# A change to a kernel

A Trainium2 kernel in raw Bass. Each change is traced through the code before it is run; then its result is given, and at the end why.

## The inputs

From the reference program:

~~~python
D_MODEL = 1024
BATCH = 1
SEQ = 256
DEPTH = 2
HEAD_DIM = 64
Q_BLOCK = 128
A_HEADS = 4
A_QK = A_HEADS * 2 * HEAD_DIM
A_V = A_HEADS * 2 * HEAD_DIM
B_HEADS = 8
B_W = B_HEADS * HEAD_DIM
GRID_W = 64
NA_ROWS_MAX = 8
NA_COLS = 16
C_HEADS = 8
C_W = C_HEADS * HEAD_DIM
C_CONFIGS = ((128, 1), (512, 4), (2048, 16))
T5_BUCKETS = 32
T5_MAX_DIST = 1024
T5_HEADS = A_HEADS + C_HEADS
D_FF = 2816
N_BRANCH = 3
IN_SPLITS = [A_QK, A_QK, A_V, B_W, B_W, B_W, C_W, C_W, C_W]
IN_COLS = sum(IN_SPLITS) + N_BRANCH * D_MODEL
EPS = 1e-6
kernel_name = "hybrid_gated_diff_na_dilated_encoder"
_drawn_inputs = setup_inputs
def setup_inputs(seed: int = 0) -> dict:
    key = jax.random.key(seed)
    ks = jax.random.split(key, 26)
    nrm = lambda k, shape, s: jax.random.normal(k, shape, jnp.float32) * s
    gain = lambda k, shape: 1.0 + 0.05 * jax.random.normal(k, shape, jnp.float32)
    D = D_MODEL
    return {
        "x": nrm(ks[0], (BATCH, SEQ, D), 1.0),
        "g_ff1": gain(ks[1], (DEPTH, D)),
        "w1_ff1": nrm(ks[2], (DEPTH, D, D_FF), D ** -0.5),
        "w3_ff1": nrm(ks[3], (DEPTH, D, D_FF), D ** -0.5),
        "w2_ff1": nrm(ks[4], (DEPTH, D_FF, D), D_FF ** -0.5),
        "g_mix": gain(ks[5], (DEPTH, D)),
        "w_in": nrm(ks[6], (DEPTH, D, IN_COLS), D ** -0.5),
        "lam_q1": nrm(ks[7], (DEPTH, HEAD_DIM), 0.1),
        "lam_k1": nrm(ks[8], (DEPTH, HEAD_DIM), 0.1),
        "lam_q2": nrm(ks[9], (DEPTH, HEAD_DIM), 0.1),
        "lam_k2": nrm(ks[10], (DEPTH, HEAD_DIM), 0.1),
        "subln_g": gain(ks[11], (DEPTH, 2 * HEAD_DIM)),
        "na_rpb": nrm(ks[12], (DEPTH, B_HEADS, 2 * NA_ROWS_MAX - 1, 2 * NA_COLS - 1), 0.5),
        "t5_table": nrm(ks[13], (T5_BUCKETS, T5_HEADS), 0.5),
        "w_br_a": nrm(ks[14], (DEPTH, A_V, D), A_V ** -0.5),
        "w_br_b": nrm(ks[15], (DEPTH, B_W, D), B_W ** -0.5),
        "w_br_c": nrm(ks[16], (DEPTH, C_W, D), C_W ** -0.5),
        "w_o": nrm(ks[17], (DEPTH, D, D), D ** -0.5),
        "g_ff2": gain(ks[18], (DEPTH, D)),
        "w1_ff2": nrm(ks[19], (DEPTH, D, D_FF), D ** -0.5),
        "w3_ff2": nrm(ks[20], (DEPTH, D, D_FF), D ** -0.5),
        "w2_ff2": nrm(ks[21], (DEPTH, D_FF, D), D_FF ** -0.5),
        "g_final": gain(ks[22], (D,)),
    }
def setup_inputs(seed=0):
    import zlib
    import numpy as np
    out = dict(_drawn_inputs(seed))
    spreads = {}
    factors = {'lam_q2': 5.341}
    for name, (base, spread) in spreads.items():
        noise = np.random.default_rng([zlib.crc32(name.encode()), seed]).standard_normal(out[name].shape)
        drawn = base * np.exp(spread * noise) if base else spread * noise
        out[name] = __import__('jax').numpy.asarray(drawn.astype(out[name].dtype))
    for name, factor in factors.items():
        out[name] = (out[name] * factor).astype(out[name].dtype)
    return out
~~~

## The kernel

This version passes the check below. Parts that the changes do not touch are left out, as marked.

~~~python
from contextlib import ExitStack
import math
import concourse.bass as bass
from concourse import mybir
F32 = mybir.dt.float32
F32R = mybir.dt.float32r
ALU = mybir.AluOpType
ACT = mybir.ActivationFunctionType
P = 128
D = 1024
S = 256
DEPTH = 2
DFF = 2816
TILES = S // P
KC = D // P
FC = 256
CHUNKS = DFF // FC
DH = 64
HEADS_W = 512
BLK = HEADS_W // P
A_HEADS, B_HEADS, C_HEADS = 4, 8, 8
GRID_W, NA_COLS, NA_ROWS = 64, 16, 8
EPS = 1e-6
BIG = 1e30
BC, BB, BA = 0, 1, 2
UCOLS = 2048
SLOTS = 3
CREDIT = 3
# ... lines 29 to 31 left out
U_QKV = 3 * CHUNKS
# ... lines 33 to 38 left out
UNITS = U_FFN2 + 3 * CHUNKS
PASSED_OVER = (U_MIX + 3, U_MIX + 12)
assert (UNITS + len(PASSED_OVER)) % SLOTS == 0
PAIRS = 12
# ... lines 43 to 45 left out
GRID_H = S // GRID_W
assert (UNITS - U_WO - 1) % SLOTS == 0 and U_MIX % SLOTS == 0
RPB_ROWS, RPB_PITCH = TILES * GRID_H, 128
# ... lines 49 to 52 left out
def slot_of(u):
    u %= UNITS
    return (u + sum(u >= p for p in PASSED_OVER)) % SLOTS
# ... lines 56 to 61 left out
PER_SLOT = [sum(slot_of(u) == s for u in range(UNITS)) for s in range(SLOTS)]
# ... lines 63 to 66 left out
def build(nc, x_in, stream, params_in, lam_in, g_final, t5_table, rpb, c_ident, c_mask, c_onehot, c_lncount, out):
    with ExitStack() as ctx:
        def sb(name, shape, dt=F32):
            return ctx.enter_context(nc.sbuf_tensor(name, shape, dt))
        def sem(name):
            return ctx.enter_context(nc.semaphore(name))
        raw = sb("raw", [P, SLOTS, UCOLS])
        whi = sb("whi", [P, SLOTS, UCOLS], F32R)
        wlo = sb("wlo", [P, SLOTS, UCOLS], F32R)
        x = sb("x", [P, TILES, D])
        xT = sb("xT", [P, KC, 2, S], F32R)
        xTh, xTl = xT[:, :, 0, :], xT[:, :, 1, :]
# ... lines 79 to 90 left out
        qkT = sb("qkT", [P, 3, 2, BLK, S])
# ... lines 92 to 98 left out
        pTh = sb("pTh", [P, 2, TILES, S], F32R)
# ... lines 100 to 113 left out
        rstd = sb("rstd", [P, 3, TILES])
# ... lines 115 to 130 left out
        bank = [ctx.enter_context(nc.psum_tensor(f"bank{i}", [P, 512], F32)) for i in range(8)]
        t5_rows = nc.dram_tensor("t5_rows", [T5_HEADS, 512], F32, kind="Internal").ap()
        masked = nc.dram_tensor("masked", [DEPTH * BLK, P, 2 * TILES * S], F32, kind="Internal").ap()
        raw_landed = [sem(f"raw_landed{s}") for s in range(SLOTS)]
        x_landed = [sem(f"x_landed{q}") for q in range(4)]
        piece_landed = [sem(f"piece_landed{k}") for k in range(9)]
        piece_hi, piece_split, warm_set = map(sem, ("piece_hi", "piece_split", "warm_set"))
        tail_done, tail_x, tail_square, tail_mean, tail_rstd, x_times_g, out0_ready, out1_early, out1_late = map(
            sem, ("tail_done", "tail_x", "tail_square", "tail_mean", "tail_rstd", "x_times_g", "out0_ready", "out1_early", "out1_late"))
        ident_landed, params_landed, const_landed, mask_landed, lam_landed, t5_stored, gfin_landed, out_stored = map(
            sem, ("ident_landed", "params_landed", "const_landed", "mask_landed", "lam_landed", "t5_stored", "gfin_landed", "out_stored"))
        bias_landed = [sem(f"bias_landed{i}") for i in range(2)]
        masked_stored = sem("masked_stored")
        half_done, unit_used, quarter_turned, h_turned, scores_ready, probs_turned, pv_done, o_turned, t5_product, y_done, row_product = map(
            sem, ("half_done", "unit_used", "quarter_turned", "h_turned", "scores_ready", "probs_turned",
                  "pv_done", "o_turned", "t5_product", "y_done", "row_product"))
        hi_ready, quarter_hi, squared, silu_done, h_hi, v_out, gate_ready, exp_done, pT_hi, v_hi, o_hi, pair_hi = map(
            sem, ("hi_ready", "quarter_hi", "squared", "silu_done", "h_hi", "v_out", "gate_ready", "exp_done",
                  "pT_hi", "v_hi", "o_hi", "pair_hi"))
        (unit_split, quarter_ready, quarter_scaled, quarter_split, meansq_ready, pair_split, diag_ready, row_ready, gated, h_split, qk_ready, biased,
         rden_ready, mixed, normed, pT_split, v_split, o_ready, a_squared, a_mean, a_normed, o_split, branch_read,
         t5_biased, a_premix, branch_added) = map(
# ... lines 153 to 160 stand in the diff
            return l * UNITS + (u + 1) + i * SLOTS
        def n_quarter(l, inst, q):
            return l * 16 + (4 * inst + q + 1)
        def n_landed(l, u, i=0):
            s = slot_of(u)
            held = sum(slot_of(v) == s for v in range(u % UNITS + 1)) + (PER_SLOT[s] if u >= UNITS else 0)
            return (l * PER_SLOT[s] + i + held) * 16
# ... lines 168 to 177 left out
        def n_summed(l, f, c, blk):
            return c * BLK + ((2 * l + f) * (CHUNKS - 1) * BLK - BLK + blk + 1)
# ... lines 180 to 184 left out
            return l * 12 + (4 * b + 2 * n + t + 1)
        def n_bias(l, s):
            per = {BC: 2, BB: 1, BA: 1}
            return 16 * DEPTH * BLK + l * (16 * sum(per[q // 4] for q in range(s % 2, PAIRS, 2))) + 16 * sum(per[q // 4] for q in range(s % 2, s + 1, 2))
        def o_turns(b, half):
            return (bank[6] if (b == BA) == (half == 1) else bank[7])[:, :].rearrange("p (a b) -> p a b", a=2)
# ... lines 191 to 196 stand in the diff
            first = 2 if j > PAIRS + 2 and j % 2 else 0
            return [bank[first][:, :], bank[first + 1][:, :]]
        block = ctx.enter_context(nc.Block())
        @block.sync
        def _(sp):
            def load(l, u, i=0):
                if l * UNITS + u >= DEPTH * UNITS:
                    return
                sp.wait_ge(unit_split, n_unit(l, before_in_slot(u), i) + CREDIT)
                sp.dma_start(raw[:, slot_of(u), :], stream[l * UNITS + i * SLOTS + u, :, :]).then_inc(raw_landed[slot_of(u)], 16)
            def load_unmasked(j):
                l, blk, ring = j // BLK, j % BLK, j % 2
                if j >= 2:
                    sp.wait_ge(masked_stored, 16 * (j - 1))
                for half in range(2):
                    row = (half * B_HEADS + 2 * blk) * RPB_ROWS
                    src = bass.AP(rpb.tensor, row * RPB_PITCH, [[2 * B_HEADS * RPB_ROWS * RPB_PITCH, DEPTH], [1, GRID_W],
                                                                [RPB_PITCH, 2 * RPB_ROWS], [1, GRID_W]])
                    sp.dma_start(bias[64 * half:64 * half + 64, ring, :, :, :].rearrange("p m t (r c) -> p (m t r) c", c=GRID_W),
                                  src[l]).then_inc(bias_landed[ring], 16)
# ... lines 217 to 219 left out
            def load_bias(l, s):
                b, blk, ring = s // 4, s % 4, s % 2
                if b == BB:
                    sp.dma_start(bias[:, ring, :, :, :].rearrange("p m t k -> p (m t k)"), masked[l * BLK + blk, :, :]).then_inc(bias_landed[ring], 16)
                    return
                for m in range(1 if b == BA else 2):
                    head = blk if b == BA else A_HEADS + 2 * blk + m
                    src = bass.AP(t5_rows.tensor, head * 512, [[1, P], [P, TILES], [1, S]])
                    sp.dma_start(bias[:, ring, m, :, :], src).then_inc(bias_landed[ring], 16)
            def load_piece(u, k):
                cols = slice(k * 512, (k + 1) * 512)
                landed = raw_landed[slot_of(u)] if k == 3 else piece_landed[3 * u + k]
                sp.dma_start(raw[:, slot_of(u), cols], stream[u, :, cols]).then_inc(landed, 16)
# ... lines 233 to 245 left out
            for l in range(DEPTH):
# ... lines 247 to 255 left out
                sp.wait_ge(masked_stored, 16 * DEPTH * BLK)
# ... lines 257 to 269 left out
            sp.dma_start(out[0, P:S, 512:D], nat[:, 3, :]).then_inc(out_stored, 16)
            sp.wait_ge(out_stored, 48)
        @block.gpsimd
        def _(pool):
# ... lines 274 to 294 left out
            while width > 1:
                width //= 2
                pool.wait_ge(lam_step, step)
                dst = products[:, :, 0:width] if width > 1 else lam_dot[:, :].rearrange("p (a d) -> p a d", d=1)
# ... lines 299 to 334 left out
        def _(act):
# ... lines 336 to 350 left out
            def quarter(l, inst, q):
                t, n = q % 2, q // 2
                dst = xTh[:, 4 * n:4 * n + 4, t * P:(t + 1) * P]
                if inst == 2:
                    act.wait_ge(quarter_turned, n_quarter(l, inst, q))
                    src = bank[6 + q % 2][:, :]
                else:
                    act.wait_ge(quarter_scaled, n_scaled(l, inst, q))
                    src = nat[:, q, :]
# ... lines 360 to 383 left out
            def copy_halves(l, f, c, u, i):
                for blk in range(BLK):
                    if blk == 0:
                        act.wait_ge(half_done, n_unit(l, u, i))
                    if blk == 2:
                        act.wait_ge(unit_used, n_unit(l, u, i) + CREDIT)
                        act.wait_ge(h_split, n_chunk(l, f, c - 1))
                    part = slice(blk % 2 * S, (blk % 2 + 1) * S)
                    act.activation((h_flat if blk >= 2 else silu_flat)[:, part], bank[4 + blk][:, S:2 * S], ACT.Copy).then_inc(half_copied, 1)
            def later_silu(l, f, c):
                act.wait_ge(a_scaled, n_scaled_a(l, f, c))
                act.activation(silu_flat, silu_flat, ACT.Silu).then_inc(silu_done, 1)
            def load_constants():
# ... lines 397 to 399 left out
                act.dma_start(gate[:, 0, 0, 0:DEPTH * 4 * DH], bass.AP(lam_in.tensor, 0, [[0, P], [1, DEPTH * 4 * DH]])).then_inc(lam_landed, 16)
# ... lines 401 to 442 left out
            def pair_to_hi(l, s):
                if s % 4 == 0:
                    act.wait_ge(qk_ready, l * 12 + s + 4)
                if s:
                    act.wait_ge(scores_ready, l * 24 + 2 * s)
                act.activation(pairh[:, :, :], qkT[:, s // 4, :, s % 4, :], ACT.Copy).then_inc(pair_hi, 1)
# ... lines 449 to 453 left out
            for l in range(DEPTH):
                later_quarters(l, 0, U_FFN1 + 2)
                ffn(l, 0, U_FFN1, 0, 1)
                later_quarters(l, 1, U_QKV + 2)
                act.wait_ge(rstd_ready, n_norm(l, 1))
                def branch(b):
                    for p in range(3):
                        u = U_QKV + 2 * p
                        to_hi(l, u + 3, b * 2)
                        if p == 0:
                            for t in range(TILES):
                                if t == 0:
# ... lines 466 to 472 stand in the diff
                act.wait_ge(t5_stored, 16)
                pair_to_hi(l, 0)
                for b in (1, 2):
                    branch(b)
                act.activation(warm[:, :], factors[:, 0, :], ACT.Exp)
                for j in range(len(MIX) + 4):
                    u = U_MIX + j
                    kind, b, n, a = MIX[j] if j < len(MIX) else ("wo", 0, 0, 0)
                    if kind == "gate" and a == 1:
                        for t in range(TILES):
                            if t == 0:
                                act.wait_ge(half_done, n_unit(l, u))
                            else:
                                act.wait_ge(unit_used, n_unit(l, u) + CREDIT)
                            act.activation(gate[:, b % 2, t, n * 512:(n + 1) * 512], bank[t][:, :], ACT.Tanh,
                                           scale=rstd[:, 1, t:t + 1]).then_inc(gate_ready, 1)
                    if j < PAIRS - 1:
                        pair_to_hi(l, j + 1)
                    for inst, q in QUARTERS_AT.get(j, []):
                        quarter(l, inst, q)
                    due = split_at(u) if j < len(MIX) + 3 else []
                    for w in due[:1]:
                        to_hi(l, w)
                    if 1 <= j <= PAIRS:
                        for m in range(2 if j <= 8 else 1):
                            act.wait_ge(probs_turned, n_probs_turned(l, j - 1, m))
                            act.activation(pTh[:, m, :, :] if j <= 8 else pTa[:, :, :], bank[4 + m][:, :].rearrange("p (a b) -> p a b", a=2),
                                           ACT.Copy).then_inc(pT_hi, 1)
                    if 1 <= j <= 8:
                        if j > 1:
                            act.wait_ge(pv_done, l * 12 + j - 1)
                        act.activation(map_columns(vh[:, :, :]), v_of_pair(j - 1), ACT.Copy).then_inc(v_hi, 1)
                    if j < PAIRS:
                        if j >= 1:
                            act.wait_ge(probs_turned, n_probs_turned(l, j - 1, 0 if j - 1 >= 8 else 1))
                        for m in range(2):
                            act.wait_ge(biased, l * 24 + 2 * j + m + 1)
                            for t in range(TILES):
                                e = act.activation(probs[:, m, t, ::-1], sneg[:, m, t, :], ACT.Exp, scale=-1.0,
                                                   bias=negmax[:, m, t:t + 1], accum_out=den[:, m, t:t + 1])
                            e.then_inc(exp_done, 1)
                    for b2, half in OT_AT.get(j, []):
                        if b2 == BA:
                            act.wait_ge(o_turned, l * 2 + half + 1)
                        else:
                            act.wait_ge(pv_done, l * 12 + 4 * b2 + 2 * half + 2)
                        if b2 == BB:
                            act.wait_ge(unit_used, n_unit(l, U_MIX + 9) + CREDIT)
                        dst, src = o_parts(b2, half)[0], o_turns(b2, half)
                        act.activation(dst, src, ACT.Copy, **({"scale": params[:, l, SUBLN:SUBLN + 1]} if b2 == BA else {})).then_inc(o_hi, 1)
# ... lines 523 to 528 left out
            for k, (t, c0, width) in enumerate([(0, 0, 512), (0, 512, 512), (1, 0, 512), (1, 512, 256)]):
                act.wait_ge(tail_x, k + 1)
                act.activation((probs[:, 0], probs[:, 1], sneg[:, 0], sneg[:, 1])[k].rearrange("p a b -> p (a b)")[:, 0:width],
                               x[:, t, c0:c0 + width], ACT.Square, scale=D ** -0.5, accum_out=tail_sums[:, k:k + 1]).then_inc(tail_square, 1)
            act.wait_ge(x_times_g, 2)
            act.wait_ge(tail_rstd, 1)
            act.activation(nat[:, 0:2, :].rearrange("p a b -> p (a b)"), gate[:, 1, 0, :], ACT.Copy, scale=tail_scale[:, 0:1]).then_inc(out0_ready, 1)
            act.wait_ge(x_times_g, 3)
            act.wait_ge(tail_rstd, 2)
            act.activation(nat[:, 2, :], gate[:, 1, 1, 0:512], ACT.Copy, scale=tail_scale[:, 1:2]).then_inc(out1_early, 1)
            act.wait_ge(out1_early, 1)
            act.dma_start(out[0, P:S, 0:512], nat[:, 2, :]).then_inc(out_stored, 16)
        @block.tensor
        def _(pe):
            def three(dst, sh, sl, mh, ml, start, stop):
                pe.matmul(dst, sh, mh, start=start, stop=False)
                pe.matmul(dst, sh, ml, start=False, stop=False)
                return pe.matmul(dst, sl, mh, start=False, stop=stop)
            def opening_unit(u, k0, dst, start, stop, order, turn_at=None, turn=None):
                s, q0 = slot_of(u), k0 // 2
                split_waited, piece_waited = set(), set()
                for at, (k, t) in enumerate(order):
# ... lines 551 to 556 left out
                    if k not in piece_waited:
                        if k < 3:
                            pe.wait_ge(piece_hi, 3 * u + k + 1)
                        else:
                            pe.wait_ge(hi_ready, n_unit(0, u))
# ... lines 562 to 564 left out
                    if k not in piece_waited:
                        if k < 3:
                            pe.wait_ge(piece_split, 3 * u + k + 1)
                        else:
                            pe.wait_ge(unit_split, n_unit(0, u) + CREDIT)
                    last = pe.matmul(dst[t], sh, ml, start=False, stop=stop and k == 3)
                    if t not in split_waited:
                        pe.wait_ge(quarter_split, n_quarter(0, 0, q0 + t))
                        last = pe.matmul(dst[t], sl, mh, start=False, stop=stop and k == 3)
                    split_waited.add(t)
                    piece_waited.add(k)
                    if k == 3:
                        last.then_inc(half_done if t == 0 else unit_used, 1)
            def unit_rows(l, u, i, th, tl, k0, dst, start, stop, before=(None, None), mid=None, pieces=False):
                s = slot_of(u)
                if not pieces:
                    pe.wait_ge(unit_split, n_unit(l, u, i) + CREDIT)
                for t in range(TILES):
                    if t == 1 and mid:
                        mid()
                    if before[t]:
                        before[t]()
                    for k in range(4):
                        if pieces and t == 0:
                            if k < 3:
                                pe.wait_ge(piece_split, 3 * u + k + 1)
                            else:
                                pe.wait_ge(unit_split, n_unit(l, u, i) + CREDIT)
                        cols, w = slice(t * P, (t + 1) * P), slice(k * 512, (k + 1) * 512)
# ... lines 594 to 599 stand in the diff
                pe.wait_ge(quarter_ready, n_quarter(l, inst, q))
                if l == -1 or l == inst == 0:
                    pe.wait_ge(x_landed[q], 16)
                if q >= 2:
                    if inst == 2:
                        pe.wait_ge(quarter_split, n_quarter(l, inst, q - 2))
                    else:
                        pe.wait_ge(quarter_scaled, n_scaled(l, inst, q - 2))
                for k in range(4):
                    c = (4 * n + k) * P
                    last = pe.transpose(bank[6 + q % 2][:, k * P:(k + 1) * P], src[:, t, c:c + P], ident[:, :])
                last.then_inc(quarter_turned, 1)
            def split(l, inst, q):
                return lambda: pe.wait_ge(quarter_split, n_quarter(l, inst, q))
            def later_quarters(l, inst):
                def go():
                    turn_quarter(l, inst, 2)
                    turn_quarter(l, inst, 3)
                return go
            def ffn(l, f, u0, inst, following):
# ... lines 620 to 672 stand in the diff
                        for j in range(2):
                            last = pe.transpose(bank[2][:, j * S + t * P:j * S + (t + 1) * P], h[:, t, j * P:(j + 1) * P], ident[:, :])
                    last.then_inc(h_turned, 1)
                def row_of_rstd():
                    pe.wait_ge(ff_ones_set, l + f + 1)
                    pe.wait_ge(ff_diag_ready, 2 * l + f + 1)
                    for t in range(TILES):
                        w = slice(t * P, (t + 1) * P)
                        last = pe.matmul(bank[3][:, w], ff_ones, ff_diag[:, w], start=True, stop=True)
                    last.then_inc(ff_row_product, 1)
                def down_to_tail(c, u):
                    s = slot_of(u)
                    pe.wait_ge(unit_split, n_unit(l, u) + CREDIT)
                    pe.wait_ge(h_split, n_chunk(l, f, c))
                    for t in range(TILES):
                        for n in range(2):
                            width = 256 if t == n == 1 else 512
                            for c0 in range(0, 512, width):
                                for j in range(2):
                                    cols, w = slice(t * P, (t + 1) * P), slice(j * D + n * 512 + c0, j * D + n * 512 + c0 + width)
                                    dst = bank[4][:, 0:width] if c0 else bank[2 * n + t][:, 0:width]
                                    last = three(dst, hTh_last[:, j, cols], hTl_last[:, j, cols], whi[:, s, w], wlo[:, s, w],
                                                 c0 > 0 and j == 0, j == 1)
                                last.then_inc(tail_done, 1)
                def down(c, u, i, start, stop):
# ... lines 698 to 700 left out
                    pe.wait_ge(unit_split, n_unit(l, u, i) + CREDIT)
                    pe.wait_ge(h_split, n_chunk(l, f, c))
                    for n in range(2):
# ... lines 704 to 712 left out
                        last.then_inc(half_done if n == 0 else unit_used, 1)
# ... lines 714 to 728 left out
                up_columns(1, u0 + 3, 0, 1, first=True)
                pe.wait_ge(ff_row_ready, 2 * l + f + 1)
                if opening:
# ... lines 732 to 744 left out
            pe.sem_inc(unit_used, CREDIT)
            pe.wait_ge(warm_set, 1)
            for _ in range(WARMING):
                pe.matmul(bank[5][:, :], warm_in[:, 0:P], warm_in[:, :], start=True, stop=True)
            pe.wait_ge(ident_landed, 16)
            for t in range(TILES):
                turn_quarter(-1, NEXT, t)
# ... lines 752 to 771 stand in the diff
                        pe.wait_ge(ones_set, l + 1)
                        pe.wait_ge(diag_ready, l + 1)
                        for t in range(TILES):
                            w = slice(t * P, (t + 1) * P)
# ... lines 776 to 789 stand in the diff
                def scores(s):
                    b = s // 4
                    pe.wait_ge(pair_split, l * 12 + s + 1)
                    if s == 0:
                        pe.wait_ge(qk_ready, l * 12 + 12)
                    for t in range(TILES):
                        for m in range(2):
                            if s and t == 0:
                                pe.wait_ge(biased, l * 24 + 2 * (s - 1) + m + 1)
                            rows = slice(DH * m, DH * m + DH)
                            dst = bank[2 + m][:, t * S:(t + 1) * S]
                            cols = slice(t * P, (t + 1) * P)
                            last = three(dst, pairh[rows, 0, cols], pairl[rows, 0, cols], pairh[rows, 1, :], pairl[rows, 1, :],
# ... lines 803 to 805 left out
                def turn_probs(s):
                    b = s // 4
                    if 1 <= s <= 8:
                        pe.wait_ge(pT_split, l * 16 + 2 * s)
                    elif s:
                        pe.wait_ge(pT_hi, n_probs_turned(l, s - 1, 0))
                    for m in range(1 if b == BA else 2):
                        if b == BA:
                            pe.wait_ge(mixed, l * 4 + (s - 8) + 1)
                        else:
                            pe.wait_ge(normed, l * 16 + 2 * s + m + 1)
                        for kb in range(TILES):
                            for t in range(TILES):
                                last = pe.transpose(bank[4 + m][:, kb * S + t * P:kb * S + (t + 1) * P],
                                                    probs[:, m, t, kb * P:(kb + 1) * P], ident[:, :])
                        last.then_inc(probs_turned, 1)
                def values(s):
# ... lines 823 to 833 left out
                    else:
# ... lines 835 to 840 left out
                        for m in range(2):
                            for kb in range(TILES):
                                w = slice(kb * P, (kb + 1) * P)
                                last = three(o_turns(b, blk // 2)[:, blk % 2, :], vh[:, m, w], vl[:, m, w], pTh[:, m, kb, :],
                                             pTl[:, m, kb, :], m == kb == 0, m == kb == 1)
                    last.then_inc(pv_done, 1)
                def turn_o(half):
                    pe.wait_ge(a_normed, l + 1)
                    if half == 0:
                        pe.wait_ge(o_split, l * 6 + 2 * BB + 2)
                    for k in range(2):
                        blk = 2 * half + k
                        for t in range(TILES):
                            last = pe.transpose(o_turns(BA, half)[:, k, t * P:(t + 1) * P], o[:, t, blk * P:(blk + 1) * P], ident[:, :])
                    last.then_inc(o_turned, 1)
                def products_read(j):
                    if j == PAIRS + 3:
                        return (None, None)
# ... lines 859 to 865 stand in the diff
                    if kind == "gate":
                        unit_rows(l, U_MIX + j, 0, xTh, xTl, 4 * a, pr, a == 0, a == 1, before=before)
                    else:
                        if n == 0:
                            pe.wait_ge(o_split, l * 6 + 2 * b + 2)
# ... lines 871 to 882 stand in the diff
                turn_quarter(l, 2, 1)
                def y_free(n, a, t):
                    def go():
                        if n == 0:
                            pe.wait_ge(quarter_split, n_quarter(l, 2, 2 * a + t))
                        elif a == 0:
                            pe.wait_ge(branch_read, n_branch(l, BA, 1, t))
                    return go
                for n in range(2):
                    for a in range(2):
# ... lines 893 to 895 left out
                        unit_rows(l, U_WO + 2 * n + a, 0, xTh, xTl, 4 * a, [bank[2 * n][:, :], bank[2 * n + 1][:, :]], a == 0, a == 1,
                                  before=(y_free(n, a, 0), y_free(n, a, 1)), mid=mid)
                ffn(l, 1, U_FFN2, 3, NEXT)
        @block.vector
        def _(dve):
            dve.memset(warm_in[:, :], 1.0).then_inc(warm_set, 1)
            dve.sem_inc(unit_split, CREDIT)
            dve.sem_inc(quarter_ready, 4)
            dve.wait_ge(params_landed, 16)
            def piece_to_lo(u, k):
                s, cols = slot_of(u), slice(k * 512, (k + 1) * 512)
                if k < 3:
                    dve.wait_ge(piece_hi, 3 * u + k + 1)
                else:
                    dve.wait_ge(hi_ready, n_unit(0, u))
                dve.tensor_tensor(wlo[:, s, cols], raw[:, s, cols], whi[:, s, cols].bitcast(F32),
                                  ALU.subtract).then_inc(unit_split if k == 3 else piece_split, 1)
            def to_lo(l, u, i=0):
# ... lines 914 to 916 left out
                dve.wait_ge(hi_ready, n_unit(l, u, i))
                dve.tensor_tensor(wlo[:, s, :], raw[:, s, :], whi[:, s, :].bitcast(F32), ALU.subtract).then_inc(unit_split, 1)
            def scale_quarter(l, inst, q):
                g = {0: G_FF1, 1: G_MIX, 3: G_FF2, NEXT: G_NEXT}[inst] + 4 * (q // 2)
                dve.wait_ge(quarter_turned, n_quarter(l, inst, q))
                dve.tensor_tensor(nat[:, q, :].rearrange("p (a b) -> p a b", a=4),
                                  bank[6 + q % 2][:, :].rearrange("p (a b) -> p a b", a=4),
                                  bcast(params[:, l % DEPTH, g:g + 4], P), ALU.mult).then_inc(quarter_scaled, 1)
            def split_quarter(l, inst, q):
                t, n = q % 2, q // 2
                src = bank[6 + q % 2][:, :] if inst == 2 else nat[:, q, :]
# ... lines 928 to 936 left out
            def mean_squares(l, j):
                dve.wait_ge(squared, n_norm(l, j) * 2)
                dve.tensor_scalar(meansq[:, :], sumsq[:, :], 1.0 / D, EPS, ALU.mult, ALU.add).then_inc(meansq_ready, 1)
            def residual(q, after_ffn=False):
                t, n = q % 2, q // 2
                w = slice(n * 512, (n + 1) * 512)
                dve.scalar_tensor_tensor(out=x[:, t, w], in0=bank[q][:, :], scalar=rstd[:, 1, t:t + 1] if after_ffn else 0.5, in1=x[:, t, w], op0=ALU.mult,
                                         op1=ALU.add).then_inc(quarter_ready, 1)
# ... lines 945 to 952 left out
            def first_h(l, f, j):
# ... lines 954 to 956 left out
                r.then_inc(ff_diag_ready, 1)
# ... lines 958 to 960 left out
            def sum_halves(l, f, c):
                for blk in range(BLK):
                    dve.wait_ge(half_copied, n_summed(l, f, c, blk))
                    part = slice(blk % 2 * S, (blk % 2 + 1) * S)
# ... lines 965 to 967 left out
                row = bass.AP(ff_row.tensor, ff_row.offset, [list(ff_row.ap[0]), [0, 2], list(ff_row.ap[-1])])
                dve.tensor_tensor(silu[:, :, :], silu[:, :, :], row, ALU.mult).then_inc(a_scaled, 1)
            def gate_later(l, f, c):
                dve.wait_ge(silu_done, n_later(l, f, c))
                dve.wait_ge(summed, n_summed(l, f, c, 3))
                dve.tensor_tensor(h_flat, h_flat, silu_flat, ALU.mult).then_inc(gated, 1)
# ... lines 974 to 991 left out
            def ffn(l, f, u0, j, following):
# ... lines 993 to 995 left out
                def chunk(c, u, i, first=False, last=False):
                    if first:
                        first_h_to_lo(l, f)
                        dve.wait_ge(ff_row_product, 2 * l + f + 1)
                        dve.tensor_copy(ff_row, bank[3][:, 0:S]).then_inc(ff_row_ready, 1)
# ... lines 1001 to 1003 left out
                    if first and l == f == 0:
                        dve.wait_ge(t5_product, 1)
                        dve.tensor_tensor(v[0:T5_HEADS, 1, 0, :], bank[1][0:T5_HEADS, :], v[0:T5_HEADS, 0, 1, :], ALU.add).then_inc(t5_biased, 1)
                    if first:
                        dve.wait_ge(ff_row_ready, 2 * l + f + 1)
# ... lines 1009 to 1025 left out
                dve.wait_ge(half_done, n_unit(l, u))
# ... lines 1027 to 1033 left out
                dve.wait_ge(unit_used, n_unit(l, u) + CREDIT)
# ... lines 1035 to 1042 left out
            for l in range(DEPTH):
                later_quarters(l, 0, 0, U_FFN1 + 2)
                ffn(l, 0, U_FFN1, 0, 1)
                later_quarters(l, 1, 1, U_QKV + 2)
                dve.wait_ge(setup_done, 4)
                def pair_to_lo(s):
                    dve.wait_ge(pair_hi, l * 12 + s + 1)
# ... lines 1050 to 1066 stand in the diff
                    r = dve.tensor_scalar(rms_diag[:, t * P:(t + 1) * P], ident[:, :], rstd[:, 0, t:t + 1], None, ALU.mult)
                r.then_inc(diag_ready, 1)
                def branch(b, first=False):
                    for p in range(3):
                        u = U_QKV + 2 * p
                        to_lo(l, u + 3, b * 2)
                        if first and p == 0:
                            dve.wait_ge(row_product, l + 1)
                            dve.tensor_copy(rms_row, bank[6][:, 0:S]).then_inc(row_ready, 1)
                            dve.wait_ge(row_ready, l + 1)
# ... lines 1077 to 1079 left out
                branch(0, first=True)
# ... lines 1081 to 1083 left out
                def add_branch(b, n, u):
                    w = slice(n * 512, (n + 1) * 512)
                    if (b, n) == (BA, 1):
                        split_quarter(l, 2, 0)
                    for t in range(TILES):
                        if t == 0:
                            dve.wait_ge(half_done, n_unit(l, u))
                        else:
                            dve.wait_ge(unit_used, n_unit(l, u) + CREDIT)
                        dve.wait_ge(gate_ready, n_branch(l, b, n, t))
                        dve.scalar_tensor_tensor(out=merged[:, t, w] if b == BC else nat[:, 2 * n + t, :],
                                                 in0=gate[:, b % 2, t, w], scalar=1.0, in1=product_banks(u - U_MIX)[t], op0=ALU.add,
                                                 op1=ALU.mult).then_inc(branch_read, 1)
# ... lines 1097 to 1100 left out
                    for t in range(TILES):
                        dve.wait_ge(branch_read, n_branch(l, b, n, t))
                        add = dve.tensor_tensor(merged[:, t, w], merged[:, t, w], nat[:, 2 * n + t, :], ALU.add)
                        add.then_inc(quarter_ready if b == BA else branch_added, 1)
# ... lines 1105 to 1117 left out
                def split_o(j):
                    for b2, half in OT_AT.get(j, []):
                        hi, lo = o_parts(b2, half)
                        dve.wait_ge(o_hi, l * 6 + 2 * b2 + half + 1)
                        dve.scalar_tensor_tensor(out=lo, in0=o_turns(b2, half), scalar=params[:, l, SUBLN:SUBLN + 1] if b2 == BA else 1.0,
                                                 in1=hi.bitcast(F32), op0=ALU.mult, op1=ALU.subtract).then_inc(o_split, 1)
                def read_values(s):
                    w = slice((s - 4 * BA) * P, (s - 4 * BA + 1) * P)
                    dve.wait_ge(pv_done, l * 12 + s + 1)
# ... lines 1127 to 1255 left out
    return np.eye(P, dtype=np.float32), mask, onehot, lncount
def weight_stream(w):
# ... lines 1258 to 1260 left out
    for l in range(DEPTH):
# ... lines 1262 to 1278 left out
        first = {BA: 0, BB: 3 * HEADS_W, BC: 6 * HEADS_W}
# ... lines 1280 to 1285 left out
        which = {BA: 0, BB: 1, BC: 2}
# ... lines 1287 to 1298 left out
def kernel(**inputs):
# ... lines 1300 to 1309 left out
    for half in range(2):
        for t in range(TILES):
            first = GRID_H - 1 - (2 * t + half) + NA_ROWS - 1
# ... lines 1313 to 1326 left out
~~~

## The check

Each version is built for the chip and then run in the instruction-level simulator with its race detector on. The run must end, and the outputs must be finite and agree with the reference within bounds. A version can fail by a data race, a semaphore race, a deadlock, NaN or inf, wrong values, a read of memory that it has not written, or a refusal by the build. The simulator fills memory that was never written with NaN and refuses most reads of bytes that still belong to an earlier tile.

## Change 1, to the kernel above

~~~diff
--- before.py
+++ after.py
@@ -153,8 +153,8 @@
             sem, ("unit_split", "quarter_ready", "quarter_scaled", "quarter_split", "meansq_ready", "pair_split", "diag_ready", "row_ready", "gated",
                   "h_split", "qk_ready", "biased", "rden_ready", "mixed", "normed", "pT_split", "v_split", "o_ready", "a_squared", "a_mean",
                   "a_normed", "o_split", "branch_read", "t5_biased", "a_premix", "branch_added"))
-        ff_diag_ready, ff_row_product, ff_row_ready, ff_ones_set, half_copied, summed, a_scaled = map(
-            sem, ("ff_diag_ready", "ff_row_product", "ff_row_ready", "ff_ones_set", "half_copied", "summed", "a_scaled"))
+        ff_diag_ready, ff_row_product, ff_row_ready, ff_ones_set, half_copied, summed, a_scaled, qk_half, qk_summed = map(
+            sem, ("ff_diag_ready", "ff_row_product", "ff_row_ready", "ff_ones_set", "half_copied", "summed", "a_scaled", "qk_half", "qk_summed"))
         pool_pow, rstd_ready, a_rstd_ready, half_set, setup_done, lam_step, bias_masked, zeros_set, ones_set = map(
             sem, ("pool_pow", "rstd_ready", "a_rstd_ready", "half_set", "setup_done", "lam_step", "bias_masked", "zeros_set", "ones_set"))
         def n_unit(l, u, i=0):
@@ -191,6 +191,12 @@
         def o_parts(b, half):
             w = slice(2 * half, 2 * half + 2)
             return (xTh[:, 4 + w.start:4 + w.stop, :], xTl[:, 4 + w.start:4 + w.stop, :]) if b == BA else (oTh[:, w, :], oTl[:, w, :])
+        def v_bank(b, t):
+            return bank[(10 * b + t) % 8]
+        def qk_bank(b, c, blk):
+            return bank[(10 * b + 2 + 4 * c + blk) % 8]
+        def n_qk(l, b, c, blk):
+            return l * 24 + b * 8 + c * 4 + blk + 1
         def v_of_pair(s):
             return v[:, s // 4, :, s % 4 * P:s % 4 * P + P].rearrange("p t (m d) -> p m t d", m=2)
         def product_banks(j):
@@ -466,7 +472,15 @@
                                     act.wait_ge(half_done, n_unit(l, u + 1, b * 2))
                                 else:
                                     act.wait_ge(unit_used, n_unit(l, u + 1, b * 2) + CREDIT)
-                                act.activation(v[:, b, t, :], bank[t][:, :], ACT.Copy, scale=rstd[:, 0, t:t + 1]).then_inc(v_out, 1)
+                                act.activation(v[:, b, t, :], v_bank(b, t)[:, :], ACT.Copy, scale=rstd[:, 0, t:t + 1]).then_inc(v_out, 1)
+                        else:
+                            for blk in range(BLK):
+                                if blk == 0:
+                                    act.wait_ge(half_done, n_unit(l, u + 1, b * 2))
+                                elif blk == 2:
+                                    act.wait_ge(unit_used, n_unit(l, u + 1, b * 2) + CREDIT)
+                                half = qk_bank(b, p - 1, blk)[:, S:2 * S]
+                                act.activation(qkT[:, b, p - 1, blk, :], half if p == 1 else half[:, ::-1], ACT.Copy).then_inc(qk_half, 1)
                         to_hi(l, u + 4, b * 2)
                 branch(0)
                 act.wait_ge(setup_done, 4)
@@ -594,6 +608,54 @@
                         last = three(dst[t], th[:, k0 + k, cols], tl[:, k0 + k, cols], whi[:, s, w], wlo[:, s, w],
                                      start and k == 0, stop and k == 3)
                     last.then_inc(half_done if t == 0 else unit_used, 1)
+            def unit_columns(l, u, i, a, dst, free=None, by_piece=False):
+                s = slot_of(u)
+                if not by_piece:
+                    pe.wait_ge(unit_split, n_unit(l, u, i) + CREDIT)
+                def with_high(k, blk, start, stop):
+                    w = slice(k * 512 + blk * P, k * 512 + (blk + 1) * P)
+                    return pe.matmul(dst[blk][:, :], whi[:, s, w], xT[:, 4 * a + k, :, :].rearrange("p a s -> p (a s)"), start=start, stop=stop)
+                def with_low(k, blk, stop):
+                    w = slice(k * 512 + blk * P, k * 512 + (blk + 1) * P)
+                    return pe.matmul(dst[blk][:, 0:S], wlo[:, s, w], xT[:, 4 * a + k, 0, :], start=False, stop=stop)
+                if by_piece:
+                    for k in range(4):
+                        if k < 3:
+                            pe.wait_ge(piece_split, 3 * u + k + 1)
+                        else:
+                            pe.wait_ge(unit_split, n_unit(l, u) + CREDIT)
+                        for blk in range(BLK):
+                            with_high(k, blk, k == 0, False)
+                        for blk in range(BLK):
+                            last = with_low(k, blk, False)
+                            if (k, blk) == (3, 1):
+                                last.then_inc(half_done, 1)
+                elif a == 0:
+                    for blk in range(BLK):
+                        if free:
+                            free(blk)
+                        for k in range(4):
+                            with_high(k, blk, k == 0, False)
+                    for blk in range(BLK):
+                        for k in range(4):
+                            last = with_low(k, blk, False)
+                        if blk == 1:
+                            last.then_inc(half_done, 1)
+                else:
+                    for blk in range(BLK):
+                        if blk % 2:
+                            for k in range(4):
+                                with_low(k, blk, False)
+                            for k in range(4):
+                                last = with_high(k, blk, False, k == 3)
+                        else:
+                            for k in range(4):
+                                with_high(k, blk, False, False)
+                            for k in range(4):
+                                last = with_low(k, blk, k == 3)
+                        if blk == 1:
+                            last.then_inc(half_done, 1)
+                last.then_inc(unit_used, 1)
             def turn_quarter(l, inst, q):
                 t, n = q % 2, q // 2
                 src = merged if inst == 2 else x
@@ -620,53 +682,8 @@
                 ab = [bank[0][:, :], bank[1][:, :]]
                 opening = l == f == 0
                 def up_columns(c, u, i, a, first=False):
-                    s, by_piece = slot_of(u), opening and first and a == 0
-                    if not by_piece:
-                        pe.wait_ge(unit_split, n_unit(l, u, i) + CREDIT)
-                    def with_high(k, blk, start, stop):
-                        w = slice(k * 512 + blk * P, k * 512 + (blk + 1) * P)
-                        return pe.matmul(bank[4 + blk][:, :], whi[:, s, w], xT[:, 4 * a + k, :, :].rearrange("p a s -> p (a s)"), start=start, stop=stop)
-                    def with_low(k, blk, stop):
-                        w = slice(k * 512 + blk * P, k * 512 + (blk + 1) * P)
-                        return pe.matmul(bank[4 + blk][:, 0:S], wlo[:, s, w], xT[:, 4 * a + k, 0, :], start=False, stop=stop)
-                    if by_piece:
-                        for k in range(4):
-                            if k < 3:
-                                pe.wait_ge(piece_split, 3 * u + k + 1)
-                            else:
-                                pe.wait_ge(unit_split, n_unit(l, u) + CREDIT)
-                            for blk in range(BLK):
-                                with_high(k, blk, k == 0, False)
-                            for blk in range(BLK):
-                                last = with_low(k, blk, False)
-                                if (k, blk) == (3, 1):
-                                    last.then_inc(half_done, 1)
-                    elif a == 0:
-                        for blk in range(BLK):
-                            if not first:
-                                pe.wait_ge(summed, n_summed(l, f, c - 1, blk))
-                            for k in range(4):
-                                with_high(k, blk, k == 0, False)
-                        for blk in range(BLK):
-                            for k in range(4):
-                                last = with_low(k, blk, False)
-                            if blk == 1:
-                                last.then_inc(half_done, 1)
-                    else:
-                        for blk in range(BLK):
-                            if blk % 2:
-                                for k in range(4):
-                                    with_low(k, blk, False)
-                                for k in range(4):
-                                    last = with_high(k, blk, False, k == 3)
-                            else:
-                                for k in range(4):
-                                    with_high(k, blk, False, False)
-                                for k in range(4):
-                                    last = with_low(k, blk, k == 3)
-                            if blk == 1:
-                                last.then_inc(half_done, 1)
-                    last.then_inc(unit_used, 1)
+                    free = None if first else (lambda blk: pe.wait_ge(summed, n_summed(l, f, c - 1, blk)))
+                    unit_columns(l, u, i, a, [bank[4 + blk] for blk in range(BLK)], free, by_piece=opening and first and a == 0)
                 def turn_first_h():
                     pe.wait_ge(gated, n_first(l, f, 1))
                     for t in range(TILES):
@@ -752,20 +769,8 @@
             for l in range(DEPTH):
                 ffn(l, 0, U_FFN1, 0, 1)
                 u = U_QKV
-                def unit_columns(u, i, k0, p, start, stop):
-                    s = slot_of(u)
-                    pe.wait_ge(unit_split, n_unit(l, u, i) + CREDIT)
-                    for blk in range(BLK):
-                        dst = bank[2 * p + blk // 2][:, blk % 2 * S:(blk % 2 + 1) * S]
-                        for k in range(4):
-                            w = slice(k * 512 + blk * P, k * 512 + (blk + 1) * P)
-                            last = three(dst, whi[:, s, w], wlo[:, s, w], xTh[:, k0 + k, :], xTl[:, k0 + k, :],
-                                         start and k == 0 and blk % 2 == 0, stop and k == 3 and blk % 2 == 1)
-                        if blk == 1:
-                            last.then_inc(half_done, 1)
-                    last.then_inc(unit_used, 1)
                 def branch(b, first=False):
-                    dst = [bank[0][:, :], bank[1][:, :]]
+                    dst = [v_bank(b, t)[:, :] for t in range(TILES)]
                     if first:
                         unit_rows(l, u, 0, xTh, xTl, 0, dst, True, False, before=(split(l, 1, 0), split(l, 1, 1)), mid=later_quarters(l, 1))
                         unit_rows(l, u + 1, 0, xTh, xTl, 4, dst, False, True, before=(split(l, 1, 2), split(l, 1, 3)))
@@ -776,14 +781,23 @@
                             last = pe.matmul(bank[6][:, w], ones, rms_diag[:, w], start=True, stop=True)
                         last.then_inc(row_product, 1)
                     else:
-                        pe.wait_ge(v_out, l * 6 + b * 2)
-                        unit_rows(l, u, b * 2, xTh, xTl, 0, dst, True, False)
+                        free = tuple((lambda t=t: pe.wait_ge(qk_summed, n_qk(l, b - 1, 0, t))) for t in range(TILES))
+                        unit_rows(l, u, b * 2, xTh, xTl, 0, dst, True, False, before=free)
                         unit_rows(l, u + 1, b * 2, xTh, xTl, 4, dst, False, True)
-                    for p in (1, 2):
-                        if not first:
-                            pe.wait_ge(qk_ready, l * 12 + b * 4 + (2 * p - 4))
-                        unit_columns(u + 2 * p, b * 2, 0, p, True, False)
-                        unit_columns(u + 2 * p + 1, b * 2, 4, p, False, True)
+                    for c in range(2):
+                        def free(blk):
+                            held = 10 * b + 2 + 4 * c + blk - 8
+                            if held < 0 and (c, blk) == (1, 0):
+                                pe.wait_ge(row_ready, l + 1)
+                            if held >= 0:
+                                owner, use = held // 10, held % 10
+                                if use < 2:
+                                    pe.wait_ge(v_out, l * 6 + owner * 2 + use + 1)
+                                else:
+                                    pe.wait_ge(qk_summed, n_qk(l, owner, (use - 2) // 4, (use - 2) % 4))
+                        dst = [qk_bank(b, c, blk) for blk in range(BLK)]
+                        unit_columns(l, u + 2 * c + 2, b * 2, 0, dst, free)
+                        unit_columns(l, u + 2 * c + 3, b * 2, 1, dst)
                 branch(0, first=True)
                 for b in (1, 2):
                     branch(b)
@@ -859,7 +873,7 @@
                     kind, b, n, _ = MIX[j - 1 if j < PAIRS + 3 else j - 2]
                     ready = gate_ready if kind == "gate" else branch_read
                     return tuple((lambda t=t: pe.wait_ge(ready, n_branch(l, b, n, t))) for t in range(TILES))
-                pe.wait_ge(v_out, l * 6 + 6)
+                pe.wait_ge(qk_summed, n_qk(l, 2, 0, 3))
                 for j, (kind, b, n, a) in enumerate(MIX):
                     pr = product_banks(j)
                     before = products_read(j) if j and a == 0 else (None, None)
@@ -871,12 +885,12 @@
                         th, tl, k0 = (xTh, xTl, 4) if b == BA else (oTh, oTl, 0)
                         turn_first = (lambda: turn_quarter(l, 2, 0)) if (b, n) == (BA, 1) else None
                         unit_rows(l, U_MIX + j, 0, th, tl, k0, pr, True, True, before=before, mid=turn_first)
+                    if 1 <= j <= PAIRS:
+                        turn_probs(j - 1)
                     if j < PAIRS:
                         scores(j)
                     if 2 <= j < PAIRS + 2:
                         values(j - 2)
-                    if 1 <= j <= PAIRS:
-                        turn_probs(j - 1)
                     if j == PAIRS + 2:
                         turn_o(0)
                         turn_o(1)
@@ -1050,17 +1064,16 @@
                     dve.tensor_tensor(pairl[:, :, :], qkT[:, s // 4, :, s % 4, :], pairh[:, :, :].bitcast(F32),
                                       ALU.subtract).then_inc(pair_split, 1)
                 def evacuate_qk(b, c):
-                    u = U_QKV + 2 * (c + 1) + 1
                     row = rms_row if c == 0 else rms_row[:, ::-1]
                     row = bass.AP(row.tensor, row.offset, [list(row.ap[0]), [0, 2], list(row.ap[-1])])
+                    for blk in range(BLK):
+                        dve.wait_ge(qk_half, n_qk(l, b, c, blk))
+                        half = qk_bank(b, c, blk)[:, 0:S]
+                        dve.tensor_tensor(qkT[:, b, c, blk, :], half if c == 0 else half[:, ::-1], qkT[:, b, c, blk, :], ALU.add).then_inc(qk_summed, 1)
                     for m in range(2):
-                        if m == 0:
-                            dve.wait_ge(half_done, n_unit(l, u, b * 2))
-                        else:
-                            dve.wait_ge(unit_used, n_unit(l, u, b * 2) + CREDIT)
-                        src = bank[2 * (c + 1) + m][:, :].rearrange("p (a b) -> p a b", a=2)
-                        dve.scalar_tensor_tensor(out=qkT[:, b, c, 2 * m:2 * m + 2, :], in0=src if c == 0 else src[:, :, ::-1],
-                                                 scalar=DH ** -0.5 if c == 0 else 1.0, in1=row, op0=ALU.mult,
+                        dve.wait_ge(qk_summed, n_qk(l, b, c, 2 * m + 1))
+                        part = qkT[:, b, c, 2 * m:2 * m + 2, :]
+                        dve.scalar_tensor_tensor(out=part, in0=part, scalar=DH ** -0.5 if c == 0 else 1.0, in1=row, op0=ALU.mult,
                                                  op1=ALU.mult).then_inc(qk_ready, 1)
                 dve.wait_ge(rstd_ready, n_norm(l, 1))
                 for t in range(TILES):
~~~

### Trace

1. The hunks in order.
- Semaphores: `qk_half`, `qk_summed` are added.
- Helpers: `v_bank(b,t)` = bank[(10b+t)%8], `qk_bank(b,c,blk)` = bank[(10b+2+4c+blk)%8], `n_qk` = 24l+8b+4c+blk+1.
- ScalarE `branch`: v is read from `v_bank`; for p = 1, 2 it copies columns S:2S of each qk bank into `qkT`, incrementing `qk_half`.
- TensorE: `unit_columns` is lifted out of `ffn`, with `dst` and `free`; `up_columns` calls it on banks 4 to 7.
- TensorE `branch`: new banks, new waits on `qk_summed`, `v_out`, `row_ready`.
- TensorE mix: the opening wait becomes `qk_summed`; `turn_probs(j-1)` moves ahead of `scores(j)` and `values(j-2)`.
- VectorE `evacuate_qk`: adds the PSUM half to `qkT`, then scales in place.

2. Bank map. Use index g = 10b + r, with r 0-1 for v, 2-5 for c=0, 6-9 for c=1.
- b=0: v 0,1; c0 2-5; c1 6,7,0,1.
- b=1: v 2,3; c0 4-7; c1 0-3.
- b=2: v 4,5; c0 6,7,0,1; c1 2-5.
The previous holder of g is g-8. For v of b=1, g=10,11 gives holders 2,3, which are (0,c0,0) and (0,c0,1); the wait is `n_qk(l, b - 1, 0, t)`. For b=2, g=20,21 gives 12,13 = (1,c0,0),(1,c0,1), the same form. In `free`, b=0 c=1 blk 2: g=10-2=8, held=0, `v_out` l*6+1; blk 3 waits l*6+2. b=1 c0: held 4..7 = (0,c0,2),(0,c0,3),(0,c1,0),(0,c1,1); use-2 = 2,3,4,5 gives exactly those. The map holds.

3. Does b=0's first use of banks 2 to 7 overlap older readers? For b=0, c=0 held is -6..-3, so no wait, banks 2-5. The FFN's later chunks left banks 4-7 for `sum_halves`, and banks 0-3 for the down products read by `residual`. The `unit_rows` before it wait through `split(l, 1, q)`, that is `quarter_split` of instance 1. These quarters derive from x after `residual` reads bank[q] for q = 0..3, so banks 2 and 3 were read. Banks 4 and 5 were summed before the last chunk's gating, which precedes `h_split` and `down`. That closes banks 2-5. Banks 6 and 7 held the turned quarters; their reading by VectorE ends in `quarter_split` or `quarter_scaled`, and the v rows wait for quarters 2 and 3. Bank 6 also holds the row product: blk 0 of c=1 waits `row_ready`, l+1, incremented by `dve.tensor_copy(rms_row, bank[6][:, 0:S])`. Bank 7 has no other reader.

4. The row product itself writes bank 6 after the v units, as before. Its wait lines stand partly out of view, but `quarter_split` is already met by then. In `first`, VectorE runs `to_lo(U+3)` and then waits `row_product`; TensorE signals it before `unit_columns(u+2)`. No cycle appears.

5. Accumulation in `unit_columns`. a=0: for each blk, `with_high` start at k=0 over all 512 columns clears the bank and writes; `with_low` adds to 0:S. a=1: blk even high then low with stop; blk odd low first, then high. The group spans one bank per blk and one `start`, so it is whole. Columns 0:S hold whi·xTh + wlo·xTh, columns S:2S whi·xTl. Their sum equals the old three products. xT with `rearrange("p a s -> p (a s)")` is contiguous [2, S], 512 wide.

6. Increments. `half_done` comes once per unit at blk 1, and `unit_used` once at the end, as in the removed version. ScalarE waits `half_done` for unit u+1, where u = U_QKV+2p, hence U_QKV+3 and +5 for p=1, 2; the second units are u+2c+3 = 3 and 5. blk 0 and 1 read after `half_done`, blk 2 and 3 after `unit_used`. In a=1 blk 1 ends with `with_high`, and the increment follows it. Correct, and `n_unit` is the same numbering for both.

7. ScalarE order: `to_hi(u+3)`, then copies, then `to_hi(u+4)`. Can this stall? At p=0 the copy needs u+1, so `to_hi` of U+3 and U+4 run around it. At p=1 it runs `to_hi(U+5)`, then waits for unit U+3, then `to_hi(U+6)`. U+3 needs wlo of U+3, split by VectorE after U+3's high part at p=0. U+6 belongs to the following branch or mix. `to_hi(U+5)` needs the slot of U+2 consumed, which TensorE does without needing those copies. TensorE b=0 c=1 `free` waits `v_out`, given at p=0. So it progresses.

8. VectorE: `evacuate_qk(b, c)` waits `qk_half` for all four blk, which needs ScalarE's copies of that p. The printed VectorE branch does `to_lo(u+3)` at p, and its remaining lines (1077 to 1079) are left out. If the evacuation sits at p=c+1 between `to_lo(u+3)` and `to_lo(u+4)`, as on ScalarE, then at p=1 VectorE waits on `qk_half` for c=0, which needs U+3 only, split at p=0. TensorE at b=1 v waits `qk_summed` (0,c0,0/1), met at p=1; at c0 blk 2 it waits (0,c1,0), needing U+5. TensorE has completed U+5 in program order. No cycle.

9. ScalarE and VectorE on the same bank. VectorE reads columns 0:S of a bank after `qk_half` for that blk, incremented by ScalarE's read on completion. So the two engines do not meet in one bank. TensorE writing other blk uses other banks, and blk 0's bank is finished at `half_done`. In a=1, low and high for blk 0 finish before blk 1, so reading banks of blk 0, 1 while blk 2, 3 are written touches different banks. That closes the collision the Trainium skill's PSUM page describes.

10. Waits inside `evacuate_qk`. The scale waits `qk_summed` at 2m+1, ordered on VectorE's own semaphore, so the in-place reread is safe. The add reads `qkT` written by ScalarE, ordered by `qk_half`. One PSUM input and one SBUF input: legal under the rule of one PSUM tensor. Reversal: ScalarE reads `half[:, ::-1]` for c=1, VectorE reverses its half and the row; all agree. The scale's m=0 wait is on blk 1 after all four were issued.

11. WAR on `qkT`: layer 1's copy into `qkT` follows layer 0's last pair read, `pair_to_lo(11)` on VectorE. Old writes were by VectorE in its own queue; now ScalarE writes. ScalarE waits `half_done` for layer 1's units, which depend on the whole of layer 0's scores through `pair_split`, TensorE's wait before `scores`. Closed. [P, 3, 2, BLK, S] is all written before use.

12. `pair_to_hi(l, 0)` waits `qk_ready` 12l+4; each `evacuate_qk` gives 2, four per branch, unchanged. pair 0 of b=0 runs before `branch(1)`.

13. Mix start. The wait is now `qk_summed` for (2,c0,3) only. c1 of b=2 occupies banks 2-5, c0 banks 6, 7, 0, 1. MIX[0] writes `product_banks(0)` = banks 0 and 1 (first is 0 for j ≤ 14). Banks 0 and 1 are (2,c0,2),(2,c0,3): covered. `scores(0)` writes banks 2 and 3, and waits `qk_ready` 12l+12, after all sums: covered. `turn_probs(0)` writes 4, 5 later still. Banks 6 and 7 are (2,c0,0/1): covered by in-order sums. b=2 v in 4, 5 was read before c1 wrote 2-5 through `free` (held 20, 21).

14. Does the reorder deadlock? At j, TensorE now does gate j, `turn_probs(j-1)`, `scores(j)`, `values(j-2)`. `turn_probs(j-1)` needs `normed` for pair j-1, from exp of j-1 on ScalarE, needing `biased`, needing `scores(j-1)`, issued earlier. It also waits `pT_split` 16l+2(j-1), the split of pair j-2, done by ScalarE at its j-1 after `probs_turned(j-2)`, issued on TensorE at j-1. ScalarE at j: `pair_to_hi(j+1)` first waits `scores_ready` 24l+2(j+1), that is both maps of `scores(j)`. `scores(j)` now follows `turn_probs(j-1)`. ScalarE at j-1 performs `pair_to_hi(j)`, needing `scores(j-1)`, then pT copies of j-2, then exp of j-1. So `normed` j-1 comes without `scores(j)`.

15. What does VectorE need at that point? Its mix loop is left out (1127 on). If it handled `biased` for pair j before `normed` for pair j-1, TensorE would wait `normed` j-1 while VectorE waits `scores_ready` j. ScalarE's printed order gives a clue: exp of j waits `probs_turned(j-1)`, and pT copies of j-1 precede the exp of j in iteration j; hence turning j-1 already precedes exp j. A VectorE that puts `biased`(j) ahead of `normed`(j-1) is compatible with the old order only. The deciding lines are not shown, and neither order is established.

16. `values(j-2)` after `turn_probs(j-1)`: banks 4 and 5 are written while pTh holds pair j-2. ScalarE's pT copy of j-1 overwrites pTh at its j; it is preceded by no `pv_done` wait for j-2 until the later line `act.wait_ge(pv_done, l * 12 + j - 1)`, which guards vh, not pTh. Is pTh overwritten before `values(j-2)` reads it? At ScalarE iteration j it copies pair j-1 into `pTh[:, m]` once `probs_turned(j-1)` arrives. Formerly `probs_turned(j-1)` followed `values(j-2)` on TensorE, whose matmuls complete in program order, so the semaphore carried the protection. Now `turn_probs(j-1)` comes before `values(j-2)`.

17. Does another wait cover it? ScalarE before that copy at iteration j: `pair_to_hi(j+1)` waits `scores_ready` 24l+2(j+1), i.e. `scores(j)`, issued between turning and values; it does not cover `values(j-2)`. At j=2: pair 0's pTh must be read by `values(0)`, issued after `turn_probs(1)` and `scores(2)`. ScalarE at j=2 copies bank 4 of pair 1 into `pTh[:, 0]` on `probs_turned`(1,0). `to_hi` and `quarter` between these name other events; `to_hi` guards weight slots. pTh is [P, 2, TILES, S], with no ring over pairs: both maps are indexed by m alone. So the write and the read of pTh for pair 0 are unordered, and on this schedule `values(0)` waits also on pair 0's `v_split`, while ScalarE is free to go once `scores(2)` ends.

18. Forecast: bank reuse and `qkT` close. The moved `turn_probs` drops the order between `values(j-2)` reading `pTh` and the copy of pair j-1 into it. A possible cycle through the unseen VectorE order is secondary. The race detector is expected to report the `pTh` access first.

Verdict before the run: it fails with a data race (chance of passing: 12 in 100).

### Result

The version failed with a data race.

~~~text
RaceCondition: Single-core race (core 0)
WRITE(pTh) without proper synchronization with prior op READ(pTh) which is PE instruction #1657, but this WRITE is only synchronized with PE instructions through #1654.
Prior Instruction I-3209 :  PE Matmult out=[dt.float32@bank6_set:[[512, 128], [1, 256]]] in=[dt.float32r@pTh_set:[[1024, 128], [1, 256]], dt.float32r@hTl_set:[[512, 128], [1, 128]]] start_tensor_calc=False stop_tensor_calc=False tile_size=(128, 128) tile_position=(0, 0) 
Current Instruction I-992 : ACT Activation wait:S[probs_turned]>=3 out=[dt.float32r@pTh_set:[[1024, 128], [1, 512]]] in=[dt.float32@bank4_set:[[512, 128], [1, 512]], 0, 1, 0] func=ActivationFunctionType.Copy  update:S[pT_hi]++1
~~~

## Trying a fix

Steps 16 and 17 found this: `probs_turned>=3` is turning of pair 1, map 0; the unordered READ, PE #1657, matches `values(0)` into `bank6`. The repair must make ScalarE wait for `pv_done` of pair j-2 before overwriting `pTh`, or unindexed `pTa`, keeping the new order.

~~~diff
--- before.py
+++ after.py
@@ -509,4 +509,6 @@
                         to_hi(l, w)
                     if 1 <= j <= PAIRS:
+                        if j > 1:
+                            act.wait_ge(pv_done, l * 12 + j - 1)
                         for m in range(2 if j <= 8 else 1):
                             act.wait_ge(probs_turned, n_probs_turned(l, j - 1, m))
~~~

`values(j-2)` raises `pv_done` to 12l+j-1, so both maps' reads end before the copy. The old order, with values ahead of turning, imposed this same dependency on ScalarE, so the wait itself should add no cycle. `pTl` is likely written after `pT_hi` and so covered too. The risk is the left-out VectorE loop: pairs 8 to 11 may need `values` before `mixed`, or another buffer may have relied on the old order. A pass is more likely than not. Chance of passing: 77 in 100.

The patched version passed the check.

The run confirms that the added wait closes the race and shows no further fault in the simulator; the patched version was not run on a chip. It cures the fault and keeps the reorder and the bank map, giving up an overlap: the copy of pair j-1 beside `values(j-2)`. That `values` reads `pTa`, and that `pTl` is written behind `pT_hi`, rest on left-out lines. The later `pv_done` wait for `vh` is now redundant.

## Why change 1 failed

The deciding rule is that a buffer which another engine reads may be overwritten only after a wait on something ordered behind its last read. By the Trainium skill's PSUM page, matmuls start and complete in program order, so before the change the `probs_turned` of pair j-1, issued behind `values(j - 2)`, also showed those reads finished. The moved line took that away.

On a chip engines synchronize only through semaphores, so the copy could overwrite probabilities still being multiplied; not run.

The trace in hindsight. The forecast was right, through steps 16 and 17, which name the buffer, the two accesses and the lost order.

Step 14 has one false detail: it says the split of pair j-2 is "done by ScalarE". ScalarE's printed copies of that pair increment `pT_hi`, and no printed ScalarE line increments `pT_split`. Its counts and its ScalarE order agree with the printed code.

Step 4 says that the row product's wait lines stand partly out of view. That is false: both TensorE waits, on `ones_set` and `diag_ready`, are printed.

Step 8 (lines 1077 to 1079) and step 15 (VectorE's mix loop) rested on left-out lines. The patched version keeps the reorder, so step 15's cycle does not occur in its simulator run.

To carry over. When a change moves a producer's instruction ahead of another on the same engine, check each wait on its semaphore for a buffer whose earlier reads or writes that wait covered only through the old program order.
